# A change to a kernel

A Trainium2 kernel in Tile for eight cores. Each change is traced through the code before it is run; then its result is given, and at the end why.

## The inputs

From the reference program:

~~~python
D_MODEL = 2048
BATCH = 1
SEQ = 512
DEPTH = 1
CHUNK = 64
Q_BLOCK = 128
N_MIXERS = 3
N_HEADS = 4
HEAD_DIM = 256
ATTN_WIDTH = N_HEADS * HEAD_DIM
DIFF_QK_DIM = HEAD_DIM // 2
D_FF = -(-8 * D_MODEL // (3 * 256)) * 256
RMS_EPS = 1e-6
DIFF_EPS = 1e-5
ALIBI_MAX_EXP = 8.0
HI = lax.Precision.HIGHEST
kernel_name = "chunk_causal_hybrid_fox_stickbreak_diffattn"
_drawn_inputs = setup_float32
def setup_float32(seed: int = 0) -> dict:
    key = jax.random.key(0)
    keys = jax.random.split(key, 20)
    D, H, A = D_MODEL, N_HEADS, ATTN_WIDTH
    n_fox = len(range(0, DEPTH, N_MIXERS))
    n_sb = len(range(1, DEPTH, N_MIXERS))
    n_diff = len(range(2, DEPTH, N_MIXERS))
    def nrm(i, shape, scale):
        return jax.random.normal(keys[i], shape, jnp.float32) * scale
    return {
        "x": nrm(0, (BATCH, SEQ, D), 1.0),
        "norm_mix": 1.0 + nrm(1, (DEPTH, D), 0.02),
        "fox_w_in": nrm(2, (n_fox, D, 3 * A + H), D ** -0.5),
        "fox_b_f": 2.0 + nrm(3, (n_fox, H), 0.5),
        "fox_w_out": nrm(4, (n_fox, A, D), A ** -0.5),
        "sb_w_in": nrm(5, (n_sb, D, 3 * A), D ** -0.5),
        "sb_w_out": nrm(6, (n_sb, A, D), A ** -0.5),
        "diff_w_in": nrm(7, (n_diff, D, 3 * A), D ** -0.5),
        "diff_lambda_q1": nrm(8, (n_diff, DIFF_QK_DIM), 0.1),
        "diff_lambda_k1": nrm(9, (n_diff, DIFF_QK_DIM), 0.1),
        "diff_lambda_q2": nrm(10, (n_diff, DIFF_QK_DIM), 0.1),
        "diff_lambda_k2": nrm(11, (n_diff, DIFF_QK_DIM), 0.1),
        "diff_subln": 1.0 + nrm(12, (n_diff, HEAD_DIM), 0.02),
        "diff_w_out": nrm(13, (n_diff, A, D), A ** -0.5),
        "norm_ffn": 1.0 + nrm(14, (DEPTH, D), 0.02),
        "ffn_w_gate_up": nrm(15, (DEPTH, D, 2 * D_FF), D ** -0.5),
        "ffn_w_down": nrm(16, (DEPTH, D_FF, D), D_FF ** -0.5),
        "final_norm": 1.0 + nrm(17, (D,), 0.02),
    }
def setup_float32(seed=0):
    import zlib
    import numpy as np
    out = dict(_drawn_inputs(seed))
    spreads = {}
    factors = {'norm_mix': 4.331, 'norm_ffn': 4.0, 'final_norm': 2.822}
    for name, (base, spread) in spreads.items():
        noise = np.random.default_rng([zlib.crc32(name.encode()), seed]).standard_normal(out[name].shape)
        drawn = base * np.exp(spread * noise) if base else spread * noise
        out[name] = __import__('jax').numpy.asarray(drawn.astype(out[name].dtype))
    for name, factor in factors.items():
        out[name] = (out[name] * factor).astype(out[name].dtype)
    return out
def setup_inputs():
    return {k: jnp.asarray(v).astype(jnp.bfloat16) for k, v in setup_float32(0).items()}
~~~

## The kernel

This version passes the check below.

~~~python
from concourse import bass, mybir
from concourse.replica_groups import get_hbm_peer
BF = mybir.dt.bfloat16
F32 = mybir.dt.float32
F32R = mybir.dt.float32r
I32 = mybir.dt.int32
ACTF = mybir.ActivationFunctionType
ALU = mybir.AluOpType
AX = mybir.AxisListType
ET = mybir.EngineType
POOL = ET.Pool
C8 = ("core_a", "core_b", "hbm")
RG = [list(range(8))]
D, S, A, DFF = 2048, 512, 1024, 5632
FS = DFF // 8
NB, BR = 2, 256
P = 128
NEG = -1.0e30
def input_shard_spec():
    return {
        "x": (None, None, C8),
        "norm_mix": (None, C8),
        "fox_w_out": (None, None, C8),
        "ffn_w_down": (None, None, C8),
        "norm_ffn": (None, C8),
        "final_norm": (C8,),
    }
def kernel(tc, ins, outs):
    nc = tc.nc
    out = outs[0]
    SYNC = mybir.DependencyInfo(mybir.DependencyClass.Sync, mybir.DependencyReason.DATA)
    NOSYNC = mybir.DependencyInfo(mybir.DependencyClass.NoSync, mybir.DependencyReason.DATA)
    with (
        tc.sbuf_pool(name="sb", bufs=1) as sb,
        tc.sbuf_pool(name="wk", bufs=2) as wk,
        tc.psum_pool(name="pm", bufs=2) as pm,
        tc.psum_pool(name="pa", bufs=2) as pa,
        tc.psum_pool(name="pg", bufs=4) as pg,
    ):
        def T(shape, dt, name):
            return sb.tile(shape, dt, name=name)
        def bank(dt=F32, pool=pm, tag="mm", name="ps"):
            return pool.tile([P, 2048 // mybir.dt.size(dt)], dt, name=name, tag=tag)
        def after(inst, *deps):
            for d in deps:
                tc.add_manual_dep(inst.ins, d.ins.name, SYNC, reason="order")
        first = {}
        def mm(o, lhsT, rhs, owner, stop=False):
            f = first.get(id(owner))
            i = nc.tensor.matmul(o, lhsT=lhsT, rhs=rhs, start=f is None, stop=stop, skip_group_check=True)
            first.setdefault(id(owner), (i, owner))
            return i
        def rsqrt(v, n, name):
            h = T([P, n], F32, name + "h")
            u = T([P, n], F32, name + "u")
            nc.vector.tensor_scalar(u[:], v, 1.0 / D, 1e-6, ALU.mult, ALU.add)
            y = T([P, n], F32, name + "y")
            yi = y[:].bitcast(I32)
            nc.vector.tensor_scalar(yi, u[:].bitcast(I32), 1, None, ALU.logical_shift_right)
            nc.vector.tensor_scalar(h[:], u[:], -0.5, None, ALU.mult)
            nc.vector.tensor_scalar(yi, yi, -1.0, float(0x5F3759DF), ALU.mult, ALU.add)
            t = T([P, n], F32, name + "t")
            for _ in range(2):
                if n == 1:
                    nc.vector.scalar_tensor_tensor(out=t[:], in0=y[:], scalar=h[:], in1=y[:], op0=ALU.mult, op1=ALU.mult)
                else:
                    nc.vector.tensor_tensor(out=t[:], in0=y[:], in1=y[:], op=ALU.mult)
                    nc.vector.tensor_tensor(out=t[:], in0=t[:], in1=h[:], op=ALU.mult)
                nc.vector.scalar_tensor_tensor(out=y[:], in0=t[:], scalar=1.5, in1=y[:], op0=ALU.add, op1=ALU.mult)
            return y
        pidv = nc.vector.partition_id()
        par = pidv % 2
        hd = pidv // 2
        pid = nc.sync.partition_id()
        xs = T([P, 4, 256], BF, "xs")
        xv = ins["x"][0].rearrange("(t p) c -> p t c", p=P)
        gmT = T([P, 2], BF, "gmT")
        gfb = T([P, 2], BF, "gfb")
        bfb = T([P, 4], BF, "bfb")
        nc.scalar.dma_start(out=xs[:, 0:2, :], in_=xv[:, 0:2, :])
        nc.scalar.dma_start(out=gmT[:], in_=ins["norm_mix"][0].rearrange("(k c) -> c k", c=P))
        nc.scalar.dma_start(out=xs[:, 2:4, :], in_=xv[:, 2:4, :])
        warm = T([P, 512], BF, "warm")
        nc.vector.memset(warm[:], 0.0)
        identb = T([P, P], BF, "identb")
        nc.gpsimd.memset(identb[:], 0.0)
        nc.gpsimd.affine_select(out=identb[:], in_=identb[:], compare_op=ALU.not_equal, fill=1.0, base=0, pattern=[[-1, P]], channel_multiplier=1)
        identr = T([P, P], F32R, "identr")
        nc.vector.tensor_copy(identr[:], identb[:])
        negtri = T([P, 512], BF, "negtri")
        nc.gpsimd.memset(negtri[:], -16.0)
        nc.gpsimd.affine_select(out=negtri[:, 0:P], in_=negtri[:, 0:P], compare_op=ALU.is_ge, fill=0.0, base=0, pattern=[[1, P]], channel_multiplier=-1)
        negtrir = T([P, 512], F32R, "negtrir")
        maskn = T([P, P], BF, "maskn")
        nc.gpsimd.memset(maskn[:], 0.0)
        nc.gpsimd.affine_select(out=maskn[:], in_=maskn[:], compare_op=ALU.is_ge, fill=NEG, base=0, pattern=[[-1, P]], channel_multiplier=1)
        onesb = T([P, 1], BF, "onesb")
        nc.vector.memset(onesb[:], 1.0)
        wm = [T([P, 8, 256], BF, "wm0")]
        wm1 = [T([P, 4, 256], BF, f"wm1{r}") for r in range(2)]
        wv = [T([P, 8, P], BF, f"wv{a}") for a in range(2)]
        wf = T([P, 2, 4], BF, "wf")
        wout = T([P, 8, 256], BF, "wout")
        gfin = T([P, 256], BF, "gfin")
        wga = [T([P, 8, 256], BF, f"wga{a}") for a in range(2)]
        wx = [T([P, 8, 768], BF, f"wx{a}") for a in range(2)]
        wub = [T([P, 8, 384], BF, f"wub{a}") for a in range(2)]
        wd = [w[:] for w in (wga[0], wga[1], wout, wm[0])]
        wd5 = wv[0][:].rearrange("p r c -> p (r c)").rearrange("p (j c) -> p j c", j=4)
        def wdown(t, r):
            return wd5[:, r] if t == 5 else wm1[r // 4][:, r % 4] if t == 4 else wd[t][:, r]
        xTs = [[T([P, BR], BF, f"xTs{b}{a}") for a in range(2)] for b in range(NB)]
        xT = [[T([P, 8, BR], BF, f"xT{b}{a}") for a in range(2)] for b in range(NB)]
        s1_s = T([P, 4, 5], F32, "s1_s")
        s1 = T([P, 8, 20], F32, "s1")
        QK = [T([P, 2, 2, BR], F32R, f"QK{b}") for b in range(NB)]
        OTs = [T([P, BR], BF, f"OTs{b}") for b in range(NB)]
        OT = [T([P, 8, BR], BF, f"OT{b}") for b in range(NB)]
        hs = [[T([P, BR], BF, f"hs{b}{a}") for a in range(2)] for b in range(NB)]
        hT = [T([P, 2, 8, S], BF, "hT")]
        hT = hT[0]
        st_s = [T([P, 2], F32, f"sts{b}") for b in range(NB)]
        st = [T([P, 8, 2], F32, f"st{b}") for b in range(NB)]
        acg = [T([P, 8, S], BF, f"acg{t}") for t in range(5)]
        acp = T([P, BR], BF, "acp")
        ac5 = T([P, 8, BR], BF, "ac5")
        fs_s = [T([P, 1 + i // 3], F32, f"fss{i}") for i in range(4)]
        fs = [T([P, 8, 1 + i // 3], F32, f"fs{i}") for i in range(4)]
        o_g = [xT[i // 2][i % 2][:].rearrange("p a b -> p (a b)").rearrange("p (r c) -> p r c", r=8) for i in range(4)]
        flat = lambda x: [y for z in x for y in (flat(z) if isinstance(z, list) else [z])]
        shared = flat([xT, s1, QK, OT, hT, st, acg, acp, ac5, fs])
        win = ins["fox_w_in"][0].rearrange("(r a p) c -> a p r c", a=2, p=P)
        wgu_v = ins["ffn_w_gate_up"][0].rearrange("(r a p) c -> a p r c", a=2, p=P)
        wd_v = ins["ffn_w_down"][0].rearrange("(r q) c -> q r c", q=FS)
        moff = (pid % 2) * A + (pid // 2) * 256
        def load(o, i, *deps):
            d = nc.sync.dma_start(out=o, in_=i)
            after(d, *deps)
            return d
        with (
            tc.collective(replica_groups=RG, shared_outs=[t[:] for t in shared], sems=40) as cc,
            tc.manual_schedule(),
        ):
            semi = iter(cc.sems)
            def gather(dst, src, pat="R p f -> S p R f", group=None):
                if group is not None:
                    if not group:
                        group.update(sem=next(semi), n=0, dst=[])
                    group["n"] += cc.remote_dma_broadcast_einops(dst, src, remote_sem=group["sem"], repeat=pat)
                    group["dst"].append(dst)
                    return
                sem = next(semi)
                n = cc.remote_dma_broadcast_einops(dst, src, remote_sem=sem, repeat=pat)
                cc.wait_inc(sem, n, acquire=[dst])
            def arrive(group):
                cc.wait_inc(group["sem"], group["n"], acquire=group["dst"])
            load(wm[0][:], win[0, :, :, bass.ds(moff, 256)])
            load(wf[:], ins["fox_w_in"][0].rearrange("(r a p) c -> r p a c", a=2, p=P)[bass.ds(pid, 1), :, :, 3 * A:3 * A + 4].rearrange("r p a c -> (r p) a c"))
            pw = bank(name="pw", pool=pg, tag="gu")
            def keep_warm(n, w=512):
                for _ in range(n):
                    nc.tensor.matmul(pw[:, 0:w], lhsT=warm[:, 0:P], rhs=warm[:, 0:w], start=True, stop=True)
            nc.scalar.preload_act_table_set("natural_log_exp_and_others")
            epsb = T([P, 1], F32, "epsb")
            nc.vector.memset(epsb[:], 1e-6)
            ssa = T([P, 2], F32, "ssa")
            gmf = T([P, 2], F32, "gmf")
            nc.vector.tensor_copy(gmf[:], gmT[:])
            ev = [[None] * 2 for _ in range(NB)]
            for b in range(NB):
                px = [bank(BF, name="px", pool=pa, tag="at") for _ in range(2)]
                for a in range(2):
                    for i in range(2):
                        nc.tensor.transpose(px[a][:, P * i:P * i + P], xs[:, 2 * b + i, P * a:P * a + P], identb[:])
                keep_warm(2, 128)
                for a in range(2):
                    ev[b][a] = nc.vector.tensor_scalar(xTs[b][a][:], px[a][:, 0:BR], gmf[:, a:a + 1], None, ALU.mult)
                    if b == 0:
                        gather(xT[0][a][:], xTs[0][a][:])
            jk = wk.tile([P, 256], BF, name="jk", tag="jk")
            jv = wk.tile([P, 256], BF, name="jv", tag="jk")
            for i in range(2):
                nc.scalar.activation(out=jk[:], in_=xs[:, i, :], func=ACTF.Square, accum_out=ssa[:, i:i + 1])
                nc.vector.tensor_tensor_reduce(out=jv[:], in0=xs[:, 2 + i, :], in1=xs[:, 2 + i, :], scale=1.0, scalar=0.0, op0=ALU.mult, op1=ALU.add, accum_out=s1_s[:, 2 + i, 4:5])
            nc.vector.tensor_copy(s1_s[:, 0:2, 4], ssa[:])
            keep_warm(2)
            pf = bank(name="pf", pool=pa, tag="at")
            for i in range(4):
                for a in range(2):
                    mm(pf[:, 4 * i:4 * i + 4], xTs[i // 2][a][:, P * (i % 2):P * (i % 2) + P], wf[:, a, :], pf, a == 1)
            sev = nc.vector.tensor_copy(s1_s[:, :, 0:4], pf[:, 0:16].rearrange("p (i c) -> p i c", i=4))
            gather(s1[:], s1_s[:].rearrange("p i c -> p (i c)"))
            nc.vector.tensor_copy(negtrir[:], negtri[:])
            load(bfb[:], ins["fox_b_f"][0:1, :].broadcast_to([P, 4]), sev)
            for rh in range(2):
                load(wm1[rh][:], win[1, :, 4 * rh:4 * rh + 4, bass.ds(moff, 256)])
            for a in range(2):
                load(wv[a][:], win[a, :, :, bass.ds(2 * A + pid * P, P)])
            keep_warm(2)
            V = T([P, 4, P], BF, "V")
            rb = T([P, S], F32, "rb")
            pq = [None, None]
            qev = [None, None]
            def qk_part(b, a, hf):
                if a == 0 and hf == 0:
                    pq[b] = [bank(name="pq", pool=pg, tag="gu") for _ in range(2)]
                for k in range(8):
                    w = wm[0][:, k] if a == 0 else wm1[k // 4][:, k % 4]
                    mm(pq[b][hf][:, 0:BR], w[:, P * hf:P * hf + P], xT[b][a][:, k, :], pq[b][hf], a == 1 and k == 7)
            def qk_half(b, a):
                for hf in range(2):
                    qk_part(b, a, hf)
            def qk_send(b):
                for hf in range(2):
                    qev[b] = nc.vector.tensor_tensor(out=QK[b][:, bass.ds(par, 1), hf, :], in0=pq[b][hf][:, 0:BR].unsqueeze(1), in1=rb[:, BR * b:BR * b + BR].unsqueeze(1), op=ALU.mult)
                sem = next(semi)
                lsem = next(semi) if b else None
                for arm in tc.SwitchCoreId(engines=[POOL], n=128):
                    peer = get_hbm_peer(arm.pa)
                    s = arm.logical % 2
                    cc.remote_dma(QK[b][:, s], QK[b][:, s], remote_sem=sem, local_sem=lsem, pid=peer.peer_pid, routing_id=peer.peer_routing_id, dma_engine_mask=peer.peer_dma_mask)
                    if b:
                        cc.wait_inc(lsem, 16, acquire_for_writing=[QK[b][:, s]])
                cc.wait_inc(sem, 16, acquire=[QK[b][:]])
            pvs = [None, None]
            def v_half(b, a):
                if a == 0:
                    pvs[b] = bank(name="pv")
                for i in range(2):
                    for k in range(8):
                        mm(pvs[b][:, P * i:P * i + P], xT[b][a][:, k, P * i:P * i + P], wv[a][:, k, :], pvs[b], a == 1 and k == 7)
            def v_rows(b):
                for i in range(2):
                    nc.scalar.activation(out=V[:, 2 * b + i, :], in_=pvs[b][:, P * i:P * i + P], func=ACTF.Copy, scale=r1f[:, 2 * b + i:2 * b + i + 1])
            def bcast(cols, n):
                pb = bank(name="pb", pool=pa, tag="at")
                for i in range(n):
                    nc.tensor.matmul(pb[:, P * i:P * i + P], lhsT=cols[:, i:i + 1].broadcast_to([P, P]), rhs=identr[:], start=True, stop=True, skip_group_check=True)
                return pb
            qk_half(0, 0)
            sr = T([P, 4, 5], F32, "sr")
            nc.vector.tensor_reduce(out=sr[:].rearrange("p i c -> p (i c)"), in_=s1[:].rearrange("p r i -> p i r"), axis=AX.X, op=ALU.add)
            r1 = T([P, 4], F32R, "r1")
            lnv = T([P, 4], F32, "lnv")
            nc.scalar.activation(out=lnv[:], in_=sr[:, :, 4], func=ACTF.Ln, bias=epsb[:], scale=1.0 / D)
            nc.scalar.activation(out=r1[:], in_=lnv[:], func=ACTF.Exp, scale=-0.5)
            r1f = r1[:].bitcast(F32)
            pb = bcast(r1, 4)
            bff = T([P, 4], F32, "bff")
            nc.vector.tensor_copy(bff[:], bfb[:])
            bfo = T([P, 1], F32, "bfo")
            nc.vector.tensor_copy(bfo[:], bff[:, bass.ds(hd, 1)])
            z = T([P, 4], F32, "z")
            nc.vector.tensor_tensor(out=z[:].unsqueeze(2), in0=sr[:, :, bass.ds(hd, 1)], in1=r1[:].unsqueeze(2), op=ALU.mult)
            nc.vector.tensor_scalar(z[:], z[:], bfo[:], None, ALU.add)
            na = T([P, 4], F32, "na")
            nc.vector.scalar_tensor_tensor(out=na[:], in0=z[:], scalar=-1.0, in1=z[:], op0=ALU.mult, op1=ALU.min)
            nc.scalar.activation(out=na[:], in_=na[:], func=ACTF.Exp)
            nc.scalar.activation(out=na[:], in_=na[:], func=ACTF.Ln, bias=1.0)
            nc.scalar.preload_act_table_set("exp_and_others")
            nc.vector.tensor_copy(rb[:], pb[:])
            ls = T([P, 4], F32R, "ls")
            nc.vector.scalar_tensor_tensor(out=ls[:], in0=z[:], scalar=0.0, in1=na[:], op0=ALU.min, op1=ALU.subtract)
            Bn = T([P, S], F32, "Bn")
            def cum():
                pB = bank(name="pB", pool=pa, tag="at")
                for i in range(4):
                    mm(pB[:, P * i:S], ls[:, i:i + 1].broadcast_to([P, P]), negtrir[:, 0:S - P * i], pB, i == 3)
                nc.scalar.copy(Bn[:], pB[:])
            sev0 = []
            def scores(b, i):
                qt = 2 * b + i
                W = P * (qt + 1)
                ps = bank(name="ps", pool=pg, tag="gu")
                q0 = P * i
                for kb in range(b + 1):
                    kw = min(BR, W - BR * kb)
                    for hf in range(2):
                        mm(ps[:, BR * kb:BR * kb + kw], QK[b][:, 0, hf, q0:q0 + P], QK[kb][:, 1, hf, 0:kw], ps, hf == 1 and kb < b)
                mm(ps[:, W - P:W], identb[:], maskn[:], ps, True)
                sf = wk.tile([P, 512], F32, name="sf", tag="tg")
                m = wk.tile([P, 1], F32, name="m")
                nc.vector.tensor_tensor_reduce(out=sf[:, 0:W], in0=ps[:, 0:W], in1=Bn[:, 0:W], scale=1.0 / 16, scalar=-3.0e38, op0=ALU.add, op1=ALU.max, accum_out=m[:])
                sev0.append(nc.vector.tensor_scalar(m[:], m[:], -1.0, None, ALU.mult))
                pe = wk.tile([P, 512], BF, name="pe", tag="pe")
                l = wk.tile([P, 1], F32, name="l")
                nc.scalar.activation(out=pe[:, 0:W], in_=sf[:, 0:W], func=ACTF.Exp, bias=m[:], accum_out=l[:])
                return qt, W, pe, l
            def normalise(sc):
                qt, W, pe, l = sc
                nc.vector.reciprocal(l[:], l[:])
                nc.vector.tensor_scalar(pe[:, 0:W], pe[:, 0:W], l[:], None, ALU.mult)
            def p_rows(sc):
                qt, W, pe, l = sc
                pp = bank(BF, name="pp", pool=pa, tag="at")
                for kb in range(qt + 1):
                    nc.tensor.transpose(pp[:, P * kb:P * kb + P], pe[:, P * kb:P * kb + P], identb[:])
                pT = wk.tile([P, 4, P], BF, name="pT")
                (nc.vector.tensor_copy if qt % 2 else nc.scalar.copy)(pT[:, 0:qt + 1, :].rearrange("p a b -> p (a b)"), pp[:, 0:W])
                return pT
            oev = [None, None]
            def pv_mm(b, pTs):
                po = bank(name="po")
                for i in range(2):
                    for kb in range(2 * b + i + 1):
                        mm(po[:, P * i:P * i + P], V[:, kb, :], pTs[i][:, kb, :], po, kb == 2 * b + i)
                oev[b] = nc.scalar.copy(OTs[b][:], po[:, 0:BR])
                gather(OT[b][:], OTs[b][:])
            xhi = [T([P, 2, BR], BF, f"xhi{b}") for b in range(NB)]
            r2c = [None, None]
            r2b = T([P, S], F32, "r2b")
            stv = [None, None]
            hev = [[None] * 2 for _ in range(NB)]
            def outproj(b):
                sq = wk.tile([P, 2, BR], BF, name="sq")
                pys = [bank(name="py", pool=pg, tag="gu") for _ in range(2)]
                for a, py in enumerate(pys):
                    for i in range(2):
                        mm(py[:, P * i:P * i + P], xs[:, 2 * b + i, P * a:P * a + P], identb[:], py, False)
                for a, py in enumerate(pys):
                    for r in range(8):
                        mm(py[:, 0:BR], wout[:, r, P * a:P * a + P], OT[b][:, r, :], py, r == 7)
                    hev[b][a] = nc.scalar.activation(out=hs[b][a][:], in_=py[:, 0:BR], func=ACTF.Copy, scale=gff[:, a:a + 1])
                    gather(hT[:, a, :, BR * b:BR * b + BR], hs[b][a][:])
                    nc.scalar.activation(out=sq[:, a, :], in_=py[:, 0:BR], func=ACTF.Square)
                    nc.vector.tensor_copy(xhi[b][:, a, :], py[:, 0:BR])
                return sq
            def stats_send(b, sq):
                pst = bank(name="pst", pool=pa, tag="at")
                for i in range(2):
                    for a in range(2):
                        mm(pst[:, i:i + 1], sq[:, a, P * i:P * i + P], onesb[:], pst, a == 1)
                stv[b] = nc.vector.tensor_copy(st_s[b][:], pst[:, 0:2])
                gather(st[b][:], st_s[b][:])
            def stats_recv(b):
                v2 = wk.tile([P, 2], F32, name="v2")
                nc.vector.tensor_reduce(out=v2[:], in_=st[b][:].rearrange("p r i -> p i r"), axis=AX.X, op=ALU.add)
                r2c[b] = rsqrt(v2[:], 2, f"r2{b}")
            def r2bcast(b):
                r2r = wk.tile([P, 2], F32R, name="r2r")
                nc.vector.tensor_copy(r2r[:], r2c[b][:])
                p = bcast(r2r, 2)
                nc.vector.tensor_scalar(r2b[:, BR * b:BR * b + BR], p[:, 0:BR], 0.5, None, ALU.mult)
            qk_half(0, 1)
            qk_send(0)
            for a in range(2):
                gather(xT[1][a][:], xTs[1][a][:])
            cum()
            gff = T([P, 2], F32, "gff")
            v_half(0, 0)
            sc = [scores(0, i) for i in range(2)]
            load(gfb[:], ins["norm_ffn"][0].rearrange("(k c) -> c k", c=P), sev0[0])
            load(wout[:], ins["fox_w_out"][0].rearrange("(k p) c -> p k c", p=P))
            v_half(0, 1)
            v_rows(0)
            for c in sc:
                normalise(c)
            qk_part(1, 0, 0)
            pT0 = [p_rows(c) for c in sc]
            qk_part(1, 0, 1)
            pv_mm(0, pT0)
            load(wga[0][:], wgu_v[0, :, :, bass.ds(pid * FS, 256)])
            qk_half(1, 1)
            qk_send(1)
            nc.vector.tensor_copy(gff[:], gfb[:])
            load(wx[0][:, :, 0:320], wgu_v[0, :, :, bass.ds(pid * FS + DFF, 320)], qev[1])
            load(gfin[:], ins["final_norm"][:].unsqueeze(0).broadcast_to([P, 256]))
            v_half(1, 0)
            sq0 = outproj(0)
            load(wga[1][:], wgu_v[1, :, :, bass.ds(pid * FS, 256)], hev[0][1])
            v_half(1, 1)
            stats_send(0, sq0)
            sc = [scores(1, i) for i in range(2)]
            v_rows(1)
            for c in sc:
                normalise(c)
            def silu_mul(g, u, n, rows, dst):
                w = rows.stop - rows.start
                tg = wk.tile([P, 512], F32, name="tg", tag="tg")
                ur = wk.tile([P, 512], F32, name="ur", tag="ur", bufs=1)
                th = wk.tile([P, 512], F32, name="th", tag="th", bufs=1)
                nc.vector.tensor_tensor(out=tg[0:n, 0:w], in0=g, in1=r2b[0:n, rows], op=ALU.mult)
                nc.scalar.activation(out=th[0:n, 0:w], in_=tg[0:n, 0:w], func=ACTF.Tanh)
                nc.vector.scalar_tensor_tensor(out=ur[0:n, 0:w], in0=u, scalar=2.0, in1=r2b[0:n, rows], op0=ALU.mult, op1=ALU.mult)
                nc.vector.scalar_tensor_tensor(out=tg[0:n, 0:w], in0=th[0:n, 0:w], scalar=1.0, in1=tg[0:n, 0:w], op0=ALU.add, op1=ALU.mult)
                return nc.vector.tensor_tensor(out=dst, in0=ur[0:n, 0:w], in1=tg[0:n, 0:w], op=ALU.mult)
            acg_group = {}
            aev = {}
            def gate_small(b):
                rows = slice(BR * b, BR * b + BR)
                pgs = [bank(name="pgu", pool=pg, tag="gu") for _ in range(2)]
                for a in range(2):
                    for g, w in enumerate((wga[a], wx[a])):
                        for t, p in enumerate(pgs):
                            for r in range(8):
                                mm(p[:, BR * g:BR * g + BR], w[:, r, P * t:P * t + P], hT[:, a, r, rows], p, a == 1 and r == 7)
                            yield pgs
            def gate_small_out(b, pgs):
                rows = slice(BR * b, BR * b + BR)
                for t, p in enumerate(pgs):
                    acs = wk.tile([P, 512], BF, name="acs", tag="acs", bufs=3)
                    aev[b, t] = silu_mul(p[:, 0:BR], p[:, BR:2 * BR], P, rows, acs[:, 0:BR])
                    gather(acg[t][:, :, rows], acs[:, 0:BR], group=acg_group)
            def gate_big(t):
                o = P * (t - 2)
                ps2 = [bank(name="pgu", pool=pg, tag="gu") for _ in range(2)]
                for g in range(2):
                    for a in range(2):
                        for r in range(8):
                            mm(ps2[g][:], wx[a][:, r, 384 + o:384 + o + P] if g == 0 else wub[a][:, r, o:o + P], hT[:, a, r, :], ps2[g], a == 1 and r == 7)
                acs = wk.tile([P, 512], BF, name="acs", tag="acs", bufs=3)
                aev[t] = silu_mul(ps2[0][:], ps2[1][:], P, slice(0, S), acs[:])
                gather(acg[t][:], acs[:], group=acg_group if t == 2 else None)
            def gate_half():
                p = bank(name="pgu", pool=pg, tag="gu")
                for a in range(2):
                    for r in range(8):
                        mm(p[:], wx[a][:, r, 256:384], hT[:, a, r, :], p, a == 1 and r == 7)
                u = wk.tile([64, S], F32, name="u", bufs=1)
                nc.scalar.copy(u[:], p[64:128, :])
                acs = wk.tile([P, 512], BF, name="acs", tag="acs", bufs=3)
                aev[5] = silu_mul(u[:], p[0:64, :], 64, slice(0, S), acs[0:64, :])
                sem = next(semi)
                for arm in tc.SwitchCoreId(engines=[POOL], n=128):
                    peer = get_hbm_peer(arm.pa)
                    s = arm.logical % 2
                    dst = acp[64 * s:64 * s + 64, :]
                    cc.remote_dma(dst, acs[0:64, BR * (1 - s):BR * (1 - s) + BR], remote_sem=sem, pid=peer.peer_pid, routing_id=peer.peer_routing_id, dma_engine_mask=peer.peer_dma_mask)
                    cc.remote_dma(dst, acs[0:64, BR * s:BR * s + BR], remote_sem=sem, pid=arm.pa.pnc, routing_id=arm.pa.rid, dma_engine_mask=peer.peer_dma_mask)
                cc.wait_inc(sem, 32, acquire=[acp[:]])
                gather(ac5[:], acp[:], group=acg_group)
                arrive(acg_group)
            q = gate_small(0)
            next(q)
            next(q)
            pT1 = [p_rows(c) for c in sc]
            next(q)
            pv_mm(1, pT1)
            stats_recv(0)
            load(wx[1][:, :, 0:320], wgu_v[1, :, :, bass.ds(pid * FS + DFF, 320)], oev[1])
            for _ in range(3):
                next(q)
            sq1 = outproj(1)
            load(wx[0][:, 0:4, 320:768], wgu_v[0, :, 0:4, bass.ds(pid * FS + 256, 448)])
            next(q)
            p0 = next(q)
            r2bcast(0)
            stats_send(1, sq1)
            load(wx[0][:, 4:8, 320:768], wgu_v[0, :, 4:8, bass.ds(pid * FS + 256, 448)], hev[1][1])
            for rh in range(2):
                load(wx[1][:, 4 * rh:4 * rh + 4, 320:768], wgu_v[1, :, 4 * rh:4 * rh + 4, bass.ds(pid * FS + 256, 448)], *([stv[1]] if rh == 0 else []))
            for a in range(2):
                for rh in range(2):
                    load(wub[a][:, 4 * rh:4 * rh + 4, :], wgu_v[a, :, 4 * rh:4 * rh + 4, bass.ds(pid * FS + DFF + 320, 384)])
            gate_small_out(0, p0)
            stats_recv(1)
            for p1 in gate_small(1):
                pass
            r2bcast(1)
            gate_small_out(1, p1)
            for t in (0, 1, 2, 5, 3, 4):
                src = wd_v[P * t + (64 if t > 1 else 0):][0:P] if t < 5 else None
                if t < 4:
                    load(wd[t], src, aev[1, 1])
                elif t == 4:
                    for rh in range(2):
                        load(wm1[rh][:], src[:, 4 * rh:4 * rh + 4], aev[1, 1])
                else:
                    for s in range(2):
                        load(wd5[64 * s:64 * s + 64], ins["ffn_w_down"][0].rearrange("(j s q) c -> s q j c", s=2, q=FS)[s, 256:320], aev[1, 1])
            gate_big(2)
            gate_half()
            gate_big(3)
            gate_big(4)
            nc.scalar.preload_act_table_set("natural_log_exp_and_others")
            def finish(rt, pieces):
                o2 = o_g[rt].rearrange("p r c -> p (r c)")
                v3 = wk.tile([P, 1], F32, name="v3")
                nc.vector.tensor_reduce(out=v3[:], in_=fs[rt][:], axis=AX.XY, op=ALU.add)
                r3 = T([P, 1], F32, f"r3{rt}")
                nc.scalar.activation(out=r3[:], in_=v3[:], func=ACTF.Ln, bias=epsb[:], scale=1.0 / D)
                nc.scalar.activation(out=r3[:], in_=r3[:], func=ACTF.Exp, scale=-0.5)
                c0 = 0
                for w, eng in pieces:
                    nc.vector.tensor_scalar(o2[:, c0:c0 + w], o2[:, c0:c0 + w], r3[:], None, ALU.mult)
                    eng.dma_start(out=out[0, P * rt:P * rt + P, c0:c0 + w], in_=o2[:, c0:c0 + w])
                    c0 += w
            class Rows:
                def __init__(self, rt, c0, w):
                    self.rt, self.c0, self.w = rt, c0, w
                    self.pd = bank(name="pd", pool=pg, tag="gu")
                    for c in range(0, w, P):
                        mm(self.pd[:, c:c + P], xhi[rt // 2][:, (c0 + c) // P, P * (rt % 2):P * (rt % 2) + P], identb[:], self.pd, False)
                def part(self, ts):
                    rt, c0, w, o = self.rt, self.c0, self.w, self.pd[:, 0:self.w]
                    for t in ts:
                        if t < 5:
                            for r in range(8):
                                mm(o, acg[t][:, r, P * rt:P * rt + P], wdown(t, r)[:, c0:c0 + w], self.pd, t == 4 and r == 7)
                        else:
                            for j in range(4):
                                mm(o, ac5[:, 2 * j + rt // 2, P * (rt % 2):P * (rt % 2) + P], wdown(5, j)[:, c0:c0 + w], self.pd, False)
                def send(self, n, last):
                    rt, c0, w = self.rt, self.c0, self.w
                    jk2 = wk.tile([P, 256], BF, name="jk2", tag="jk")
                    nc.scalar.activation(out=jk2[:, 0:w], in_=self.pd[:, 0:w], func=ACTF.Square, accum_out=fs_s[rt][:, n:n + 1])
                    o_s = wk.tile([P, 256], BF, name="o_s")
                    nc.vector.tensor_tensor(out=o_s[:, 0:w], in0=self.pd[:, 0:w], in1=gfin[:, c0:c0 + w], op=ALU.mult)
                    if last:
                        gather(fs[rt][:], fs_s[rt][:])
                    gather(o_g[rt][:, :, c0:c0 + w], o_s[:, 0:w])
            sp, act = nc.sync, nc.scalar
            rows = [Rows(rt, 0, 256) for rt in range(2)]
            for x in rows:
                x.part((0, 1, 2, 5, 3))
            for x in rows:
                x.part((4,))
                x.send(0, True)
            rows = Rows(2, 0, 256)
            rows.part((0, 1, 2, 5, 3, 4))
            for rt in range(2):
                finish(rt, ((1024, sp), (1024, sp)))
            rows.send(0, True)
            for n in range(2):
                rows = Rows(3, P * n, P)
                rows.part((0, 1, 2, 5, 3, 4))
                if n == 0:
                    finish(2, ((1024, sp), (1024, sp)))
                rows.send(n, n == 1)
            finish(3, ((256, sp), (512, act), (640, sp), (640, act)))
~~~

## The check

Each version is built for the chip and then run in the instruction-level simulator with its race detector on. The run must end, and the outputs must be finite and agree with the reference within bounds. A version can fail by a data race, a semaphore race, a deadlock, NaN or inf, wrong values, a read of memory that it has not written, or a refusal by the build. The simulator fills memory that was never written with NaN and refuses most reads of bytes that still belong to an earlier tile. Tile gives a tile its slot at its first write; tiles of one tag take their slots in the order in which the code first writes them, while other ready work may be reordered; a deadlock over slots is found when the kernel is built. The race detector takes semaphore waits and drains, with what follows from them, as order. Queue order serves between TensorE's matmuls and transposes, except in the row-tile case below; on another engine it does not order a compute instruction's write after an earlier compute instruction's read, whatever the distance. It also counts as data races, when nothing orders them, two engines on one PSUM bank and 32-partition quadrant, reads included; two matmuls from different row tiles of one tiling mode into one bank and quadrant; and two Pool instructions in which different Q7 cores both read or both write the same 16 partitions, the cores being counted from each operand's start partition. A wait on an engine's compute instruction covers its earlier compute instructions. Most reads of SBUF or PSUM bytes last written under another tensor's name are refused, padding included.

## Change 1, to the kernel above

~~~diff
--- before.py
+++ after.py
@@ -348,26 +348,25 @@
             cum()
             gff = T([P, 2], F32, "gff")
             v_half(0, 0)
+            v_half(0, 1)
+            v_rows(0)
             sc = [scores(0, i) for i in range(2)]
             load(gfb[:], ins["norm_ffn"][0].rearrange("(k c) -> c k", c=P), sev0[0])
             load(wout[:], ins["fox_w_out"][0].rearrange("(k p) c -> p k c", p=P))
-            v_half(0, 1)
-            v_rows(0)
             for c in sc:
                 normalise(c)
             qk_part(1, 0, 0)
             pT0 = [p_rows(c) for c in sc]
             qk_part(1, 0, 1)
             pv_mm(0, pT0)
-            load(wga[0][:], wgu_v[0, :, :, bass.ds(pid * FS, 256)])
+            load(wga[0][:], wgu_v[0, :, :, bass.ds(pid * FS, 256)], oev[0])
             qk_half(1, 1)
             qk_send(1)
             nc.vector.tensor_copy(gff[:], gfb[:])
-            load(wx[0][:, :, 0:320], wgu_v[0, :, :, bass.ds(pid * FS + DFF, 320)], qev[1])
-            load(gfin[:], ins["final_norm"][:].unsqueeze(0).broadcast_to([P, 256]))
+            sq0 = outproj(0)
+            load(wx[0][:, :, 0:320], wgu_v[0, :, :, bass.ds(pid * FS + DFF, 320)], hev[0][1])
+            load(wga[1][:], wgu_v[1, :, :, bass.ds(pid * FS, 256)])
             v_half(1, 0)
-            sq0 = outproj(0)
-            load(wga[1][:], wgu_v[1, :, :, bass.ds(pid * FS, 256)], hev[0][1])
             v_half(1, 1)
             stats_send(0, sq0)
             sc = [scores(1, i) for i in range(2)]
@@ -452,6 +451,7 @@
             for a in range(2):
                 for rh in range(2):
                     load(wub[a][:, 4 * rh:4 * rh + 4, :], wgu_v[a, :, 4 * rh:4 * rh + 4, bass.ds(pid * FS + DFF + 320, 384)])
+            load(gfin[:], ins["final_norm"][:].unsqueeze(0).broadcast_to([P, 256]))
             gate_small_out(0, p0)
             stats_recv(1)
             for p1 in gate_small(1):
@@ -473,17 +473,23 @@
             gate_big(3)
             gate_big(4)
             nc.scalar.preload_act_table_set("natural_log_exp_and_others")
-            def finish(rt, pieces):
+            def finish(rt, pieces, hold=None):
                 o2 = o_g[rt].rearrange("p r c -> p (r c)")
                 v3 = wk.tile([P, 1], F32, name="v3")
                 nc.vector.tensor_reduce(out=v3[:], in_=fs[rt][:], axis=AX.XY, op=ALU.add)
                 r3 = T([P, 1], F32, f"r3{rt}")
-                nc.scalar.activation(out=r3[:], in_=v3[:], func=ACTF.Ln, bias=epsb[:], scale=1.0 / D)
-                nc.scalar.activation(out=r3[:], in_=r3[:], func=ACTF.Exp, scale=-0.5)
+                k = 1.0
+                if rt == 3:
+                    k = D ** 0.5
+                    nc.gpsimd.tensor_scalar(r3[:], v3[:], D * 1e-6, -0.5, ALU.add, ALU.pow)
+                else:
+                    nc.scalar.activation(out=r3[:], in_=v3[:], func=ACTF.Ln, bias=epsb[:], scale=1.0 / D)
+                    nc.scalar.activation(out=r3[:], in_=r3[:], func=ACTF.Exp, scale=-0.5)
                 c0 = 0
                 for w, eng in pieces:
-                    nc.vector.tensor_scalar(o2[:, c0:c0 + w], o2[:, c0:c0 + w], r3[:], None, ALU.mult)
-                    eng.dma_start(out=out[0, P * rt:P * rt + P, c0:c0 + w], in_=o2[:, c0:c0 + w])
+                    nc.vector.tensor_scalar(o2[:, c0:c0 + w], o2[:, c0:c0 + w], r3[:], k, ALU.mult, ALU.mult)
+                    if eng is not None:
+                        eng.dma_start(out=out[0, P * rt:P * rt + P, c0:c0 + w], in_=o2[:, c0:c0 + w])
                     c0 += w
             class Rows:
                 def __init__(self, rt, c0, w):
@@ -505,10 +511,11 @@
                     jk2 = wk.tile([P, 256], BF, name="jk2", tag="jk")
                     nc.scalar.activation(out=jk2[:, 0:w], in_=self.pd[:, 0:w], func=ACTF.Square, accum_out=fs_s[rt][:, n:n + 1])
                     o_s = wk.tile([P, 256], BF, name="o_s")
-                    nc.vector.tensor_tensor(out=o_s[:, 0:w], in0=self.pd[:, 0:w], in1=gfin[:, c0:c0 + w], op=ALU.mult)
+                    oi = nc.vector.tensor_tensor(out=o_s[:, 0:w], in0=self.pd[:, 0:w], in1=gfin[:, c0:c0 + w], op=ALU.mult)
                     if last:
                         gather(fs[rt][:], fs_s[rt][:])
                     gather(o_g[rt][:, :, c0:c0 + w], o_s[:, 0:w])
+                    return oi
             sp, act = nc.sync, nc.scalar
             rows = [Rows(rt, 0, 256) for rt in range(2)]
             for x in rows:
@@ -521,10 +528,13 @@
             for rt in range(2):
                 finish(rt, ((1024, sp), (1024, sp)))
             rows.send(0, True)
-            for n in range(2):
-                rows = Rows(3, P * n, P)
-                rows.part((0, 1, 2, 5, 3, 4))
-                if n == 0:
-                    finish(2, ((1024, sp), (1024, sp)))
-                rows.send(n, n == 1)
-            finish(3, ((256, sp), (512, act), (640, sp), (640, act)))
+            rows = Rows(3, 0, P)
+            rows.part((0, 1, 2, 5, 3, 4))
+            finish(2, ((1024, sp), (1024, None)))
+            rows.send(0, False)
+            rows = Rows(3, P, P)
+            rows.part((0, 1, 2, 5, 3, 4))
+            oi = rows.send(1, True)
+            late = sp.dma_start(out=out[0, 2 * P:3 * P, 1024:2048], in_=o_g[2].rearrange("p r c -> p (r c)")[:, 1024:2048])
+            after(late, oi)
+            finish(3, ((256, act), (512, sp), (640, act), (640, sp)))
~~~

### Trace

**1. The hunks in order.**
- Attention phase: `v_half(0, 1)` and `v_rows(0)` move ahead of `scores(0, i)`. This touches `pvs[0]` (pool `pm`), `V`, and the TensorE and ScalarE order.
- `load(wga[0])` gains a wait on `oev[0]`.
- `outproj(0)` moves ahead of `v_half(1, 0)`. The `wx[0]` load moves behind it with the wait changed to `hev[0][1]`, and the `wga[1]` load loses its own.
- The `gfin` load moves behind the `wub` loads.
- `finish` gets an unused `hold`, a factor `k`, a GpSimd `pow` for row tile 3, and pieces with no engine.
- `send` returns `oi`.
- The tail is unrolled: the second half of row tile 2 goes out through `late`, and row tile 3's pieces change queue.

**2. Inputs of the earlier `v_half(0, 1)`.** It reads `xT[0][1]` and `wv[1]`. `qk_half(0, 1)`, earlier on TensorE, already reads `xT[0][1]`, so its arrival is already needed. The `wv` loads stand on the sync queue behind `bfb`, which waits on `sev`, a VectorE copy made before any score. `v_rows(0)` reads `r1f`, a view of `r1`, written by the `Exp` before `bcast(r1, 4)`. Nothing there depends on `scores(0, i)`.

**3. PSUM slots around it.** Could the new order close a slot cycle?
- `pm` has two banks: first writes are `pvs[0]`, `po` of block 0, `pvs[1]`, `po` of block 1. That order is the old one.
- `pvs[1]` takes the slot of `pvs[0]`, released by `v_rows(0)`, now earlier still. The second `po` takes the slot of the first, released by `oev[0]`.
- `pg` has four: `pw`, `pq[0]` twice, `ps`, `ps`, `pq[1]` twice, then the `pys` of `outproj(0)`. `v_half` takes no `pg` bank, so this sequence is unchanged.
- `pa`: `pB`, `pp`, `pp`, `pst` also stay in order.

No cycle appears. `start` in `mm` is keyed by the owner object kept in `first`, so each bank still gets one first matmul, and both `i` column groups of `pvs[b]` share it. The Trainium skill's PSUM page states that later groups in one bank then find their bits clear and overwrite, which is the wanted result.

**4. Sync queue waits.** Could an in-order wait on the sync queue block a load that its own predecessor needs?
- `gfb` waits on `sev0[0]`, a VectorE instruction inside `scores(0, 0)`, needing `QK[0]`, `Bn` and `maskn`. No later load feeds it.
- `wout` follows.
- `wga[0]` waits on `oev[0]`, the ScalarE copy of `pv_mm(0)`. That needs `V`, `pT0` and `wv`, all supplied by earlier loads.
- `wx[0]` waits on `hev[0][1]`, inside `outproj(0)`. It needs `OT[0]`, `wout` and `gff`; `gff` comes from `gfb`. Both loads stand before this one.
- `wga[1]` follows. Its first reader is `gate_small(0)`, later.

Every wait points backwards, so the queue drains.

**5. `outproj(0)` earlier.** `gff` is filled by `nc.vector.tensor_copy(gff[:], gfb[:])`, still printed ahead of it. `OT[0]` comes from the gather in `pv_mm(0)` with `acquire=[dst]`. The gathers into `hT[:, a, :, 0:256]` write bytes that nothing wrote before, so an earlier send overwrites no reader. `xs` is still only read. `sq0` takes the first of two `sq` slots, is read by `stats_send(0, sq0)`, and `sq1` takes the other. `v_half` calls `next(semi)` nowhere, so semaphore numbering is the same as before.

**6. `gfin`.** Its only reads are in `send`, through `in1=gfin[:, c0:c0 + w]`, far after the moved load. A tracked RAW edge covers it. The `wd` loads behind it wait on `aev[1, 1]`; `aev[1, 1]` does not read anything loaded after `gfin`.

**7. The arithmetic for row tile 3.** The old value is (v/D + 1e-6)^-0.5. The new one is (v + D·1e-6)^-0.5 times `D ** 0.5`. Taking 1/D out of the bracket gives sqrt(D)·(v + D·1e-6)^-0.5, the same number. With D = 2048 the added term is 0.002048 and the factor 45.25. The sum v is of squares, so the base is positive and `pow` yields no NaN. For row tiles 0 to 2, `k` is 1.0 and the second multiply changes nothing.

**8. Operands of the new Pool instruction.** `r3` and `v3` are `[P, 1]` F32 in SBUF, so GpSimd's lack of a PSUM port does not matter. The scalars are immediates. Whether this engine accepts `ALU.pow` the Trainium skill does not say; its elementwise ops are software on the Q7 cores. `v3` is written by a VectorE reduce and `r3` read by VectorE, both crossing engines with tracked edges. All operands start at partition 0, so each core meets only its own 16 partitions, as with `identb`. `v3` has two slots: row tile 3 takes that of row tile 1, whose ScalarE `Ln` reader is tracked. The VectorE `tensor_scalar` has one pointer scalar in F32 plus an immediate, and its tensor input and output start in the same quadrant.

**9. Does the Pool instruction block sends?** It comes after every `gather`, the last being `gather(o_g[3][:, :, 128:256])`. No send follows it on any core, so even a blocked Pool queue withholds nothing from a peer.

**10. The unrolled tail.**
- First trip: `Rows(3, 0, 128)`, its parts, `finish(2, ...)`, `send(0, False)`.
- Second: `Rows(3, 128, 128)`, its parts, `send(1, True)`.

That equals the old loop, with `last` true only for n = 1. `fs_s[3]` is `[P, 2]`; columns 0 and 1 are both written before `gather(fs[3])`. `o_s` slots alternate as before, and semaphores total the same: one in the first send, two in the second.

**11. `late`.** `finish(2)` scales both 1024-column pieces; the one with `None` issues no DMA. Is `out[0, 256:384, 1024:2048]` still covered, and with scaled data? `late` writes exactly those rows and columns and reads `o_g[2]` columns 1024 to 2047, after the VectorE scaling in program order. `after(late, oi)` also waits on a later VectorE instruction. The bytes are `xT[1][0]`, while the row tile 3 gather lands in `xT[1][1]`, so nothing overwrites them.

**12. Final pieces.** 256 + 512 + 640 + 640 = 2048. Output ranges are disjoint, so sharing them between the sync and ScalarE queues needs no order. Each DMA reads columns scaled just before, and later scalings touch other columns.

**13. Reuse of `xT` by remote writes.** `o_g[0]` and `o_g[1]` alias `xT[0]`, `o_g[2]` and `o_g[3]` alias `xT[1]`. The reader moved latest is `v_half(1, 0)`. A peer sends `o_g` only after collecting every core's `acg`. This core's `acg` sends follow `gate_small` on TensorE, which follows `v_half(1, 1)`; matmuls complete in program order by the skill's tensor-engine page. The read is over before the write.

**14. Weighing.** No fault was found. The riskiest new access is the Pool `pow` writing `r3`, closed for ordering by the tracked VectorE read in `nc.vector.tensor_scalar(o2..., r3[:], k, ...)`; its legality as an operation is the remaining doubt. Next comes `late`, closed by its tracked read and by `after(late, oi)`. The forecast is that the version passes.

Verdict before the run: it passes the check (chance of passing: 87 in 100).

### Result

The version was refused by the build.

~~~text
AssertionError: tensor_scalar on nc.gpsimd: op0=add and op1=pow must each be one of bypass, add, subtract, mult, max, min, is_equal, is_gt, is_ge, is_le, is_lt, the Pool engine's TENSOR_SCALAR op set (neuron-cc: NCC_IXCG966 "Instruction engine check failed (Pool)"; a bit-vector op pair is a Vector-engine-only form there, NCC_IBIR766). not_equal and the bit-vector ops run on nc.vector.tensor_scalar; divide, pow, mod and abs_max on neither engine's tensor_scalar
~~~

## Trying a fix

The message refuses `nc.gpsimd.tensor_scalar` with op0=add and op1=pow: `pow` is outside the Pool engine's listed set, and the message adds that `nc.vector.tensor_scalar` has no `pow` either. Change 1 sets this off with `nc.gpsimd.tensor_scalar(r3[:], v3[:], D * 1e-6, -0.5, ALU.add, ALU.pow)` in `finish`, built only for `rt == 3`. No other printed line uses `pow`. Steps 8 and 14 left this legality open. A repair has to supply (v/D + 1e-6)^-0.5 in accepted operations and keep it off ScalarE, as the change wants. The printed helper `rsqrt` does so on VectorE with a shift, mult and add, and already serves `stats_recv`. It divides by D itself, so the factor `k` of `D ** 0.5` has to go, or the rows would come out about 45 times too large.

~~~diff
--- before.py
+++ after.py
@@ -478,15 +478,13 @@
                 v3 = wk.tile([P, 1], F32, name="v3")
                 nc.vector.tensor_reduce(out=v3[:], in_=fs[rt][:], axis=AX.XY, op=ALU.add)
-                r3 = T([P, 1], F32, f"r3{rt}")
-                k = 1.0
                 if rt == 3:
-                    k = D ** 0.5
-                    nc.gpsimd.tensor_scalar(r3[:], v3[:], D * 1e-6, -0.5, ALU.add, ALU.pow)
+                    r3 = rsqrt(v3[:], 1, f"r3{rt}")
                 else:
+                    r3 = T([P, 1], F32, f"r3{rt}")
                     nc.scalar.activation(out=r3[:], in_=v3[:], func=ACTF.Ln, bias=epsb[:], scale=1.0 / D)
                     nc.scalar.activation(out=r3[:], in_=r3[:], func=ACTF.Exp, scale=-0.5)
                 c0 = 0
                 for w, eng in pieces:
-                    nc.vector.tensor_scalar(o2[:, c0:c0 + w], o2[:, c0:c0 + w], r3[:], k, ALU.mult, ALU.mult)
+                    nc.vector.tensor_scalar(o2[:, c0:c0 + w], o2[:, c0:c0 + w], r3[:], None, ALU.mult)
                     if eng is not None:
                         eng.dma_start(out=out[0, P * rt:P * rt + P, c0:c0 + w], in_=o2[:, c0:c0 + w])
~~~

No `pow` remains, and the scaling line returns to the form that passed before. New are the `n == 1` branch of `rsqrt`, which no earlier call used, and four small `[P, 1]` tiles in place of one. Its per-partition scalar `h[:]` is F32 like `y[:]`, and two Newton steps serve bf16 outputs. SBUF appears to have several KiB free. A fault elsewhere in the reordered attention phase or in `late` could still show, but none was found, so a pass is likely. Chance of passing: 88 in 100.

The patched version passed the check.

The run confirms that the refusal is gone and that the whole patched version passes; it was not run on a chip. The patch cures the fault for the check and keeps row tile 3's root off ScalarE. It gives up the Pool engine for that root: eight instructions of `rsqrt` now stand in VectorE's queue. The reordered attention phase and `late` passed together with it, and no run tested either alone.

## Why change 1 failed

The build tests the engine, the instruction form and each of its two ops against a set, a rule stated in the message itself. Ordering and arithmetic play no part in that test, and one op outside the set is enough. Before the change the root of every row tile in `finish` was `Ln` followed by `Exp` on ScalarE, so the rule was never put to the test.

On a chip. The build refuses this version, so no program exists and nothing reaches a chip.

The trace in hindsight. Step 8 fell short. It left open whether GpSimd accepts `ALU.pow` and went on to test memory, dtype, partitions and slots. Step 14 kept the question as "the remaining doubt" under a forecast of 87.

The printed code gave a warning but not the rule. Every other inverse root avoids `pow`: `rsqrt` uses a shift, the constant `0x5F3759DF` and two refinement rounds, and the remaining roots use `Ln` and `Exp` on ScalarE. No `pow` and no GpSimd `tensor_scalar` stands anywhere in the kernel before the change. The op set is printed only in the message, so a reader needed to know it; the novelty should have lowered the confidence.

Step 7's algebra is right, but the patched version does not need its factor: `rsqrt` multiplies by `1.0 / D` before it adds 1e-6, so `k` is gone. The orders claimed for the moved loads, `outproj(0)` and `late` concern lines that the patched version keeps, and it passed. The runs showed no second fault.

To carry over. When a change uses an ALU op in an instruction form or on an engine where the kernel has not used it before, check that op against the op set of that exact instruction form on that engine. Sound operands, ordering and algebra do not make an instruction legal.
